# A change to a kernel

A Trainium2 kernel in raw Bass. Each change is traced through the code before it is run; then its result is given, and at the end why.

## The inputs

From the reference program:

~~~python
D_MODEL = 1024
BATCH = 1
SEQ = 256
DEPTH = 2
N_MIXERS = 2
N_LAYERS_A = (DEPTH + 1) // 2
N_LAYERS_B = DEPTH // 2
A_HEADS = 4
A_QK_DIM = D_MODEL // (2 * A_HEADS)
A_V_DIM = D_MODEL // A_HEADS
A_CHUNK = 128
A_HQ = A_HEADS * A_QK_DIM
A_HV = A_HEADS * A_V_DIM
A_IN_COLS = 2 * A_HQ + 2 * A_HV + 2 * A_HEADS
B_HEADS = 8
B_HEAD_DIM = D_MODEL // (2 * B_HEADS)
B_V_DIM = 2 * B_HEAD_DIM
B_ROT_DIM = B_HEAD_DIM // 4
ROPE_THETA = 500000.0
Q_BLOCK = 128
B_IN_COLS = 3 * D_MODEL
N_EXPERTS = 16
N_GROUPS = 4
EXPERTS_PER_GROUP = N_EXPERTS // N_GROUPS
TOP_K = 2
D_EXPERT = 512
MOE_BLOCK = 128
EPS = 1e-6
RW_HEADS = 8
RW_HEAD = 64
RW_DIM = RW_HEADS * RW_HEAD
RW_LORA_W = 64
RW_LORA_A = 64
RW_LORA_G = 128
RW_SPLITS = [RW_DIM, 2 * RW_DIM, 3 * RW_DIM, 3 * RW_DIM + RW_LORA_W,
             3 * RW_DIM + RW_LORA_W + RW_LORA_A]
SG_GROUPS = 4
SG_CHUNK = 128
SG_GROUP_DIM = 128
SG_DIM = SG_GROUPS * SG_GROUP_DIM
AB_IN_DIM = AB_SHIFT_DIM + 2 * SG_DIM
MLA_HEADS = 16
def setup_inputs(seed=0):
    out = dict(first_inputs(seed))
    for name, value in second_inputs(seed + 1).items():
        if name != "x":
            out[name + "_2"] = value
    return out
def setup_inputs(seed=0):
    import zlib
    import numpy as np
    out = dict(_drawn_inputs(seed))
    spreads = {}
    factors = {'a_h_norm': 3.146,
     'b_q_norm': 5.425,
     'b_k_norm': 7.773,
     'b_lam_k1': 2.699,
     'b_lam_k2': 3.351,
     'b_o_norm': 3.678,
     'rw_w2_2': 8.0,
     'rw_a0_2': 2.877,
     'rw_k_k_2': 8.0,
     'rw_k_a_2': 4.887,
     'rw_gn_g_2': 8.0,
     'rw_gn_b_2': 7.707,
     'sg_ln_g_2': 8.0,
     'sg_ln_b_2': 8.0,
     'sg_b_2': 2.749,
     'mla_q_norm_2': 8.0,
     'mla_kv_norm_2': 8.0,
     'moe_b_group_2': 8.0,
     'moe_b_expert_2': 8.0}
    for name, (base, spread) in spreads.items():
        noise = np.random.default_rng([zlib.crc32(name.encode()), seed]).standard_normal(out[name].shape)
        drawn = base * np.exp(spread * noise) if base else spread * noise
        out[name] = jnp.asarray(drawn.astype(out[name].dtype))
    for name, factor in factors.items():
        out[name] = (out[name] * factor).astype(out[name].dtype)
    return out
~~~

## The kernel

This version passes the check below. Parts that the changes do not touch are left out, as marked.

~~~python
from contextlib import ExitStack, contextmanager
import math
import numpy as np
import concourse.bass as bass
from concourse import mybir
F32 = mybir.dt.float32
I32 = mybir.dt.int32
ALU = mybir.AluOpType
ACT = mybir.ActivationFunctionType
AX_X = mybir.AxisListType.X
P = 128
D = 1024
KT = D // P
S = 256
TT = S // P
# ... lines 16 to 27 left out
RC = 32
# ... lines 29 to 76 left out
    names, at, parts = {}, 0, []
# ... lines 78 to 108 left out
def stage(nc, tag, names):
    names = names.split()
    with ExitStack() as held:
        sems = [held.enter_context(nc.semaphore(f"{tag}_{n}", num=STAGE_SEM0 + i)) for i, n in enumerate(names)]
        with nc.Block() as block:
            yield (block, *sems)
        nc.all_engine_barrier(sems_to_clear=range(STAGE_SEM0, STAGE_SEM0 + len(names)))
def linker(eng, sem):
    count = [0]
    def link(ins):
        count[0] += 1
        ins.then_inc(sem, 1)
        eng.wait_ge(sem, count[0])
    return link
def marker(eng, sem):
    count = [0]
    def mark(ins):
        count[0] += 1
        ins.then_inc(sem, 1)
        return count[0]
    def need(mark_no):
        eng.wait_ge(sem, mark_no)
    return mark, need
# ... lines 132 to 136 left out
        def sb(name, shape, dt=F32):
# ... lines 138 to 142 left out
        self.B = [self.big[:, i * BUF:(i + 1) * BUF] for i in range(NBUF)]
        self.PS = ctx.enter_context(nc.psum_tensor("PS", [P, 8, BANK], F32))
# ... lines 145 to 149 left out
        self.act_rows = sb("act_rows", [P, 512])
        self.ada_win = sb("ada_windows", [P, KT, 63])
        self.ada_ones = sb("ada_ones", [P, 63])
        self.ident = sb("ident", [P, P])
        self.ones = sb("ones", [P, P])
        self.ones64 = sb("ones64", [P, P])
# ... lines 156 to 162 left out
        at, _ = VCOL[name]
        return self.vec[:, at + j:at + j + w]
    def const(self, name):
        at, w = self.cnames[name]
        return self.consts[:, at:at + w]
    def row(self, name, j=0, w=None):
        at, ww = RCOL[name]
# ... lines 170 to 172 left out
        _, a, b = self.plan[u].shape
# ... lines 174 to 190 left out
    out, at = [], 0
# ... lines 192 to 197 left out
def project(C, tag, tiles, units, evict, on="act", nb=4, loads=(), late={}, late_evict=None,
            vector=None, vector_end=None, scalar_at={}, tensor_at={}):
# ... lines 200 to 202 left out
    for i, (u, _, _, _) in enumerate(tiles):
# ... lines 204 to 208 left out
        def _(sp):
            for dst, src in loads:
                sp.dma_start(dst, src).then_inc(landed, 16)
            C.refill(sp, u0, units)
            if loads:
                sp.wait_ge(landed, 16 * len(loads))
# ... lines 215 to 248 left out
            def _(act):
                evictions(act)
        else:
            @block.vector
            def _(dve):
                evictions(dve)
        if late or vector:
            @block.vector
            def _(dve):
                link = linker(dve, chain)
                if vector:
                    vector(dve, link, evicted, aside, reply, landed)
                for i in sorted(late):
                    dve.wait_ge(summed, i + 1)
                    late_evict(link, i, C.PS[0:tiles[i][2], i % nb, 0:tiles[i][3]]).then_inc(late_evicted, 1)
                if vector_end:
                    vector_end(dve, link, evicted)
    C.used += units
def cm_tiles(C, u, x, cols=None, m=P, kt=KT, at=0):
# ... lines 268 to 271 left out
def tm_tiles(C, u, x, kt=KT, cols=slice(None)):
# ... lines 273 to 275 left out
def norm(C, tag, src, groups, per, mat, n, eps, sq, out, post=None, affine=None, center=None, floor=None,
         setup=None, loads=(), before=None):
    nc = C.nc
    v = lambda x: x if len(x.shape) == 3 else x.rearrange("p (j t) -> p j t", t=S)
    src, sq = v(src), v(sq)
# ... lines 281 to 292 left out
            def _(sp):
                for dst, s in loads:
                    sp.dma_start(dst, s).then_inc(landed, 16)
                sp.wait_ge(landed, 16 * len(loads))
# ... lines 297 to 375 left out
def modulated_norm(C, tag, gain, shift, scale, loads=(), before=None):
# ... lines 377 to 384 left out
def layer_norm(C, tag, src, g, b, loads=(), before=None):
# ... lines 386 to 392 left out
        def _(act):
            nc.scalar.activation(C.small[:, 8:16], C.v("c", 0, 8), ACT.Silu).then_inc(silu, 1)
        @block.vector
        def _(dve):
            nc.vector.memset(C.ada_ones[:, :], 0.0).then_inc(cleared, 1)
            nc.vector.memset(C.ada_win[:, :, :], 0.0).then_inc(cleared, 1)
            dve.wait_ge(silu, 1)
            dve.wait_ge(cleared, 2)
            nc.vector.memset(C.ada_ones[:, 31:32], 1.0)
            nc.vector.tensor_copy(C.ada_win[:, :, 31:32], C.small[:, 8:16].unsqueeze(2))
def ada_unit(C, pe, at, u, last_u=23):
# ... lines 404 to 415 left out
        last = C.nc.vector.tensor_scalar(acc, w[:, k, :], c, None, ALU.mult) if k == 0 else \
# ... lines 417 to 420 left out
def ada_finish(C, tag, units=0, first=0, n=24):
    nc = C.nc
    u0 = C.used
    rows = C.B[8][:, 512:1024]
# ... lines 425 to 427 left out
            def _(sp):
                C.refill(sp, u0, units)
        @block.scalar
        def _(act):
            act.wait_ge(summed, 1)
            nc.scalar.copy(rows, C.PS[:, ADA_BANK, :]).then_inc(taken, 1)
        @block.tensor
        def _(pe):
            for u in range(units):
                ada_unit(C, pe, u0 + u, first + u, first + units - 1)
            nc.tensor.transpose(C.PS[:, 0, 0:P], C.ident[:, :], C.ident[:, :]).then_inc(summed, 1)
            pe.wait_ge(taken, 1)
            for j in range(4):
                last = nc.tensor.transpose(C.PS[:, 1, j * P:(j + 1) * P], rows[:, j * P:(j + 1) * P], C.ident[:, :])
            last.then_inc(turned, 1)
        @block.vector
        def _(dve):
            link = linker(dve, chain)
            dve.wait_ge(turned, 1)
            got = C.PS[:, 1, :].rearrange("p (j g u) -> p u j g", g=4, u=32)[:, first:first + n]
            m = C.mod[:, 4 * first:4 * (first + n)]
            link(nc.vector.tensor_reduce(m.rearrange("p (u j) -> p u j", j=4), got, AX_X, ALU.add))
            nc.vector.tensor_tensor(m, m, C.v("b_ada", 4 * first, 4 * n), ALU.add)
# ... lines 451 to 459 left out
def attention(C, tag, items, scale, causal, maps, scores, values, combine, buf, mask):
# ... lines 461 to 464 left out
    E = [buf[:, i * W:(i + 1) * W].rearrange("p (m k) -> p m k", m=maps) for i in range(4)]
    at = 4 * W
# ... lines 467 to 473 left out
    bank = lambda i, w0, w1: C.PS[:, first[i % ahead]:first[i % ahead] + maps, w0:w1]
    with stage(nc, tag, "chain scored limit expd probs transposed probs_T pv_done out") as (
# ... lines 476 to 511 left out
        def _(dve):
            mark, need = marker(dve, chain)
            for i in range(n + 2):
                j = i - 2
                if i < n:
                    nk = nks[i]
                    dve.wait_ge(scored, i + 1)
                    if causal:
                        diag = bank(i, (nk - 1) * P, nk * P)
                        masked = mark(nc.vector.tensor_tensor(diag, diag, mask.unsqueeze(1).to_broadcast([P, maps, P]), ALU.add))
# ... lines 522 to 597 left out
    at = [i for i, x in enumerate(ML_UNITS) if x == "w"]
# ... lines 599 to 615 left out
        for n, at in enumerate(fold_at):
# ... lines 617 to 650 left out
        def _(act):
            act.wait_ge(abs_z, 1)
            nc.scalar.activation(tmp, tmp, ACT.Exp, scale=-1.0).then_inc(log1p, 1)
            act.wait_ge(log1p, 1)
            nc.scalar.activation(tmp, tmp, ACT.Ln, bias=1.0).then_inc(log1p, 1)
            act.wait_ge(u_ready, 2)
            nc.scalar.activation(emt, emt, ACT.Exp)
        @block.sync
        def _(sp):
            C.refill(sp, a0, 2)
        @block.tensor
        def _(pe):
            for x in range(2):
                ada_unit(C, pe, a0 + x, 12 + x)
            pe.wait_ge(u_ready, 1)
            for tt in range(TT):
                last = nc.tensor.transpose(C.PS[:, 0, 4 * tt:4 * tt + 4], u[:, tt * P:(tt + 1) * P], C.ident[0:4, 0:4])
            last.then_inc(u_T, 1)
# ... lines 669 to 675 left out
        def _(sp):
            C.refill(sp, a0 + 2, 10)
# ... lines 678 to 735 left out
        def _(act):
            for h in range(4):
                act.wait_ge(clamped, h + 1)
                nc.scalar.activation(Dm[h % 2], Dm[h % 2], ACT.Exp).then_inc(expd, 1)
# ... lines 740 to 755 left out
def diff_attention(C):
# ... lines 757 to 761 left out
    rot, mask, inv = m[:, 0:P], m[:, P:2 * P], m[:, 256:257]
# ... lines 763 to 777 left out
    half = float(np.nextafter(np.float32(math.pi), np.float32(0)))
# ... lines 779 to 808 left out
    with ExitStack() as held:
        squared, square_sum, logged, root, normed, scaled, turned, roped = (
# ... lines 811 to 880 left out
def mla(C):
# ... lines 882 to 890 left out
    rot, mask = m[:, 0:P], m[:, P:2 * P]
# ... lines 892 to 961 left out
def cross_attention(C, tag, src, gain, bias):
# ... lines 963 to 978 left out
    means, squares = C.PS[:, 4, 0:S], C.PS[:, 5, 0:S]
    with ExitStack() as held:
        mean_sum, centered, squared, square_sum, logged, root, scaled, normed = (
# ... lines 982 to 1069 left out
def route(C, tag, M, X, hier):
    nc = C.nc
    E, G = M.E, 4
# ... lines 1073 to 1080 left out
        at = o[0]
# ... lines 1082 to 1084 left out
    tmp, h1, h2, mk, sel, gs = take(E), take(E), take(E), take(E), take(E), take(E)
    pair = take(24)
# ... lines 1087 to 1091 left out
    with stage(nc, tag, "chain logits sig chosen ranks ex") as (block, chain, logits, sig, chosen, ranks, ex):
# ... lines 1093 to 1127 left out
        def _(dve):
# ... lines 1129 to 1144 left out
            gt = gs[:, :, 0:G]
# ... lines 1146 to 1195 left out
    live, before, key, hit, one = (o1(i) for i in range(5))
# ... lines 1197 to 1214 left out
def build_pick(nc, M, e, done):
    for tt in range(TT):
        for x in range(2):
            col = bass.ds(e + x, 1)
# ... lines 1219 to 1230 left out
        last = nc.tensor.transpose(C.PS[0:w, 3, tt * P:(tt + 1) * P], M.pick_w[:, tt, 0:w], C.ident[:, :])
# ... lines 1232 to 1237 left out
def row_product(C, x, ws, bank, col=slice(None), ks=None):
# ... lines 1239 to 1253 left out
        last = nc.tensor.transpose(C.PS[:, bank, f * P:f * P + w], M.act[0:w, f * P:(f + 1) * P], C.ident[0:w, 0:w])
# ... lines 1255 to 1259 left out
        last = nc.tensor.matmul(C.PS[:, bank, j * S:(j + 1) * S], M.yg[0:w, d * P:(d + 1) * P], gT[0:w, :],
                                start=True, stop=True)
# ... lines 1262 to 1266 left out
def experts(C, tag, M, sources, halves):
# ... lines 1268 to 1272 left out
    with stage(nc, tag, names) as (block, picked, gathered, taken, first_done, gate_done, up_done, silu_done, act_ready, act_turned,
                                   actT_ready, down_done, y_taken, scattered, added, gT_moved, chain):
        @block.sync
        def _(sp):
            with sp.Fori(0, pairs - 1) as i:
                for j in range(6):
                    v = u0 + RING + j
                    src = sources[j // 2](2 * i + (2 + j % 2))
                    sp.wait_ge(C.slot_free[v % RING], i + v // RING)
                    sp.dma_start(C.unit(v), src).then_inc(C.slot_loaded[v % RING], 16)
            C.refill(sp, u0 + 6 * (pairs - 1), 6)
# ... lines 1284 to 1325 left out
        def _(act):
            act.wait_ge(gathered, 1)
            take_gathered(C, M, P, taken)
            with act.Fori(0, pairs) as p:
# ... lines 1330 to 1341 left out
                for half in range(2):
                    act.wait_ge(down_done, 2 * p + (half + 1))
                    if half:
                        for j in range(4, 6):
                            act.sem_inc(C.freed(u0 + j), 1)
                    nc.scalar.copy(M.yg[:, half * 512:(half + 1) * 512], C.PS[:, 5 + half, :]).then_inc(y_taken, 1)
        @block.vector
        def _(dve):
            build_pick(nc, M, 0, picked)
            nc.vector.memset(M.gT, 0.0).then_inc(y_taken, 1)
            nc.vector.memset(M.yg, 0.0).then_inc(y_taken, 1)
            nc.vector.memset(M.yacc, 0.0).then_inc(added, 1)
            list_left(C, M, linker(dve, chain))
            with dve.Fori(0, pairs) as p:
# ... lines 1356 to 1359 left out
                for j in range(2, 4):
                    dve.sem_inc(C.freed(u0 + j), 1)
# ... lines 1362 to 1370 left out
def experts_left(C, tag, M, loads, gate, up):
    nc = C.nc
    names = "gate_in up_in down_in picked gathered taken gate_done silu_done act_ready act_turned actT_ready down_done y_taken scattered added"
    with stage(nc, tag, names) as (block, gate_in, up_in, down_in, picked, gathered, taken, gate_done, silu_done, act_ready, act_turned,
# ... lines 1375 to 1383 left out
        def _(sp):
            def body(n):
                e = entry(sp, 1, n, M.E - 1)
                parts = [(dst, src(e)) for dst, src in loads]
                sp.wait_ge(down_done, n + 1)
                for (dst, src), loaded in zip(parts, (gate_in, up_in, down_in)):
                    sp.dma_start(dst, src).then_inc(loaded, 16)
            blocks(sp, body)
        @block.tensor
        def _(pe):
            pe.sem_inc(down_done, 1)
            def body(n):
# ... lines 1396 to 1398 left out
                pe.wait_ge(taken, n + 1)
# ... lines 1400 to 1408 left out
                row_product(C, M.actT, [M.ow_down], 6, slice(512, 1024)).then_inc(down_done, 1)
                pe.wait_ge(y_taken, n + 1)
# ... lines 1411 to 1415 left out
        def _(act):
            def body(n):
# ... lines 1418 to 1425 left out
                nc.scalar.copy(M.yg[0:64, :], C.PS[0:64, 5:7, :].rearrange("p b n -> p (b n)")).then_inc(y_taken, 1)
            blocks(act, body)
        @block.vector
        def _(dve):
            dve.sem_inc(added, 1)
            def body(n):
                e, first = entry(dve, 1, n, M.E - 1), entry(dve, 9, n, S - 64)
                for tt in range(TT):
                    col = bass.ds(e, 1)
# ... lines 1435 to 1452 left out
def moe1(C, tag, l):
# ... lines 1454 to 1457 left out
    src = (lambda e: gu[e, :, 0:4, :], lambda e: gu[e, :, 4:8, :], lambda e: dn[e])
# ... lines 1459 to 1466 left out
def moe2(C, tag, l):
# ... lines 1468 to 1471 left out
    src = (lambda e: g[e], lambda e: u[e], lambda e: d[e])
# ... lines 1473 to 1479 left out
def mixer_ab_loads(C):
    t = C.t
    W, w2, g2 = C.B[3], C.B[9][:, 0:512], C.B[9][:, 512:1024]
    Hf = C.H[:, :, :].rearrange("p j t -> p (j t)")
# ... lines 1484 to 1489 left out
def mixer_ab(C, close):
    nc = C.nc
    B = C.B
    half = lambda b, i: tiles3(b, 4 * i, 4)
# ... lines 1494 to 1570 left out
    A, G = half(B[3], 0), half(B[3], 1)
# ... lines 1572 to 1581 left out
    KK, BV = half(B[5], 0), half(B[5], 1)
    K2, E = half(B[6], 0), half(B[6], 1)
    At, Bt, Kt, Rt = half(B[7], 0), half(B[7], 1), half(B[8], 0), half(B[8], 1)
    RN = half(B[8], 1)
    BON = A
    flat = lambda x: x.rearrange("p j t -> p (j t)")
    PC = C.small[:, 32:64].rearrange("p (j c) -> p j c", j=4)
    def decays(dve, link, evicted, aside, reply, landed):
# ... lines 1590 to 1592 left out
        link(nc.vector.memset(flat(E).rearrange("p (n c) -> p n c", c=RC)[:, :, 0:1], 0.0))
        dve.wait_ge(evicted, 4)
        link(nc.vector.tensor_scalar(LW, LW, -math.exp(-0.5), None, ALU.mult))
        link(nc.vector.tensor_tensor_scan(flat(CS), flat(E), flat(LW), 0.0, ALU.mult, ALU.add))
        nc.vector.tensor_tensor(LW, CS, LW, ALU.subtract)
        dve.wait_ge(evicted, 8)
        for j in range(4):
            last = nc.vector.tensor_scalar(K2[:, j, :], A[:, j, :], 1.0, C.v("rw_k_a_2", j), ALU.subtract, ALU.mult)
        link(last)
        link(nc.vector.scalar_tensor_tensor(K2, K2, 1.0, k, ALU.add, ALU.mult))
        for j in range(4):
            nc.vector.scalar_tensor_tensor(E[:, j, :], r[:, j, :], C.v("rw_r_k_2", j), K2[:, j, :], ALU.mult, ALU.mult)
    project(C, "rw_lora", tiles, 0, evict, vector=decays)
    def post(link, b):
        w = slice(2 * b, 2 * b + 2)
# ... lines 1608 to 1613 stand in the diff
        @block.tensor
        def _(pe):
            for j in range(4):
# ... lines 1617 to 1623 stand in the diff
                    for j in range(4):
                        last = nc.tensor.transpose(C.PS[:, 2 + 2 * n + tt, j * P:(j + 1) * P],
                                                   src[:, j, tt * P:(tt + 1) * P], C.ident[:, :])
                last.then_inc(turned, 1)
        @block.scalar
        def _(act):
            nc.scalar.activation(Bt, CS, ACT.Exp, scale=-1.0).then_inc(expd, 1)
            nc.scalar.activation(Rt, CS, ACT.Exp).then_inc(expd, 1)
            nc.scalar.activation(At, LW, ACT.Exp).then_inc(expd, 1)
            act.wait_ge(expd, 3)
            for n, dst in enumerate((Vtok, Btok, Ktok)):
                act.wait_ge(turned, n + 1)
                nc.scalar.copy(dst, C.PS[:, 2 + 2 * n:4 + 2 * n, :])
        @block.vector
        def _(dve):
# ... lines 1639 to 1650 stand in the diff
    OT, NT = m8(B[1][:, 0:1024]), m8(B[1][:, 1024:2048])
    X0 = m8(B[9][:, 0:1024])
# ... lines 1653 to 1839 stand in the diff
        link(last)
    def post(link, b):
        w = slice(2 * b, 2 * b + 2)
        for j in range(2 * b, 2 * b + 2):
            last = nc.vector.scalar_tensor_tensor(YI[:, j, :], YI[:, j, :], C.v("rw_gn_g_2", j), RN[:, j, :], ALU.mult, ALU.mult)
        link(last)
        link(nc.vector.tensor_tensor(YI[:, w, :], YI[:, w, :], BON[:, w, :], ALU.add))
        nc.vector.tensor_tensor(MIX[:, w, :], YI[:, w, :], G[:, w, :], ALU.mult)
    norm(C, "rw_gn", YT, 4, 1, C.ones64[:, :], 64, GN_EPS_COL, B[7][:, 0:1024], RN, post, center=YI, setup=setup)
    T = tiles3(B[0])
    project(C, "ab_out", cm_tiles(C, 0, MIX) + cm_tiles(C, 1, MIX), 2, add_alpha(C, T), on="dve",
            loads=cross_attention_loads(C))
    return T
def weight_plan(t):
# ... lines 1854 to 1878 left out
def two_blocks(nc, t, cnames, out):
    with ExitStack() as ctx:
        C = Chip(nc, t, ctx, cnames)
        C.plan = weight_plan(t)
        with stage(nc, "start", "landed") as (block, landed):
            @block.sync
            def _(sp):
                small = [(C.vec[:, :], t["vec"]), (C.ident[:, :], C.const("ident")), (C.ones[:, :], C.const("ones")),
                         (C.ones64[:, :], C.const("ones64")), (C.X[:, :, :], t["x_T"])] + mlstm_loads(C)
                for dst, src in small:
                    sp.dma_start(dst, src).then_inc(landed, 16)
                for v in range(RING):
                    C.load(sp, v)
                sp.wait_ge(landed, 16 * len(small))
            @block.vector
            def _(dve):
                for col, value in ((EPS_COL, EPS), (LN_EPS_COL, LN_EPS), (GN_EPS_COL, GN_EPS), (ONE_COL, 1.0)):
                    nc.vector.memset(C.small[:, col:col + 1], value)
# ... lines 1897 to 1916 left out
            def _(sp):
                sp.dma_start(out, C.X[:, :, :]).then_inc(stored, 16)
                sp.wait_ge(stored, 16)
def column(a):
    return np.ascontiguousarray(np.asarray(a, np.float32).reshape(-1, P).T)
def lay_out(x):
# ... lines 1923 to 1934 left out
    rows = []
# ... lines 1936 to 1971 left out
~~~

## The check

Each version is built for the chip and then run in the instruction-level simulator with its race detector on. The run must end, and the outputs must be finite and agree with the reference within bounds. A version can fail by a data race, a semaphore race, a deadlock, NaN or inf, wrong values, a read of memory that it has not written, or a refusal by the build. The simulator fills memory that was never written with NaN and refuses most reads of bytes that still belong to an earlier tile.

## Change 1, to the kernel above

~~~diff
--- before.py
+++ after.py
@@ -1608,6 +1608,9 @@
         link(nc.vector.tensor_tensor(KK[:, w, :], KK[:, w, :], RN[:, w, :], ALU.mult))
         nc.vector.tensor_tensor(BV[:, w, :], KK[:, w, :], A[:, w, :], ALU.mult)
     norm(C, "rw_kkn", KK, 4, 1, C.ones64[:, :], 1, None, At, RN, post, floor=1e-12)
+    Bs, Ks = BV, K2
+    by_chunk = lambda x: x.rearrange("p j (c u) -> p j c u", u=RC)
+    to_end = PC.unsqueeze(3).to_broadcast([P, 4, S // RC, RC])
     Btok, Ktok = (B[4][:, i * 1024:(i + 1) * 1024].rearrange("p (t c) -> p t c", t=TT) for i in range(2))
     Htok, Vtok = (B[2][:, i * 1024:(i + 1) * 1024].rearrange("p (t c) -> p t c", t=TT) for i in range(2))
     with stage(nc, "rw_scale", "chain expd bonus made turned") as (block, chain, expd, bonus, made, turned):
@@ -1617,7 +1620,7 @@
                 last = nc.tensor.matmul(C.PS[:, j // 2, (j % 2) * S:(j % 2 + 1) * S], C.ones64[:, :], E[:, j, :],
                                         start=True, stop=True)
             last.then_inc(bonus, 1)
-            for n, src in enumerate((v, Bt, Kt)):
+            for n, src in enumerate((v, Bs, Ks)):
                 if n:
                     pe.wait_ge(made, n)
                 for tt in range(TT):
@@ -1639,12 +1642,15 @@
             link = linker(dve, chain)
             dve.wait_ge(expd, 1)
             link(nc.vector.tensor_tensor(Kt, K2, Bt, ALU.mult))
-            nc.vector.tensor_tensor(Bt, BV, Bt, ALU.mult).then_inc(made, 2)
+            link(nc.vector.tensor_tensor(Bt, BV, Bt, ALU.mult))
+            dve.wait_ge(expd, 2)
+            link(nc.vector.tensor_copy(PC, by_chunk(Rt)[:, :, :, RC - 1]))
+            nc.vector.tensor_tensor(by_chunk(Bs), by_chunk(Bt), to_end, ALU.mult).then_inc(made, 1)
+            nc.vector.tensor_tensor(by_chunk(Ks), by_chunk(Kt), to_end, ALU.mult).then_inc(made, 1)
             dve.wait_ge(bonus, 1)
             nc.vector.tensor_tensor(BON, C.PS[:, 0:2, :].rearrange("p b (h t) -> p (b h) t", t=S), v, ALU.mult)
+            nc.vector.tensor_tensor(Rt, r, Rt, ALU.mult)
             dve.wait_ge(expd, 3)
-            link(nc.vector.tensor_copy(PC, flat(Rt).rearrange("p (j c u) -> p j c u", j=4, u=RC)[:, :, :, RC - 1]))
-            nc.vector.tensor_tensor(Rt, r, Rt, ALU.mult)
             nc.vector.scalar_tensor_tensor(At, At, -1.0, KK, ALU.mult, ALU.mult)
     m8 = lambda x: x.rearrange("p (h c) -> p h c", c=P)
     UM, UT = m8(B[0][:, 0:1024]), m8(B[0][:, 1024:2048])
@@ -1653,187 +1659,277 @@
     Hf = C.H[:, :, :].rearrange("p j t -> p (j t)")
     WT = m8(Hf[:, 0:1024])
     masks = [Hf[:, 1024 + i * P:1024 + (i + 1) * P] for i in range(5)]
-    m_d, m_dT, m_oT, m_ltT, m_leT = (x.unsqueeze(1).to_broadcast([P, 8, P]) for x in masks)
-    ident8 = C.ident[:, :].unsqueeze(1).to_broadcast([P, 8, P])
+    m_d, m_dT, m_oT, m_ltT, m_leT = (x.unsqueeze(1).to_broadcast([P, 4, P]) for x in masks)
+    ident4 = C.ident[:, :].unsqueeze(1).to_broadcast([P, 4, P])
     MB, MK = (b.rearrange("p (t h c) -> p t h c", t=TT, h=8) for b in (B[5], B[6]))
-    GT = At
+    Gtok = [C.act_rows[:, :], B[9][:, 0:512]]
     Y, Zs = UM, UT
-    def bank8(b):
-        return C.PS[:, b:b + 2, :].rearrange("p b (h c) -> p (b h) c", c=P)
-    for tb in range(TT):
-        tc = slice(tb * P, (tb + 1) * P)
-        rows = [(slice(64 * (i // 4), 64 * (i // 4) + 64), i % 4) for i in range(8)]
-        hcol = [slice(P * (i % 4) + 64 * (i // 4), P * (i % 4) + 64 * (i // 4) + 64) for i in range(8)]
-        def products(pe, bank, lhs, rhs):
-            for i, (rw, pair) in enumerate(rows):
-                last = nc.tensor.matmul(bank8(bank)[:, i, :], lhs[rw, pair, tc], rhs[rw, pair, tc], start=True, stop=True)
-            return last
-        def each(bank, lhs, rhs):
-            for i in range(8):
-                last = nc.tensor.matmul(bank8(bank)[:, i, 0:rhs.shape[2]], lhs[:, i, :], rhs[:, i, :], start=True, stop=True)
-            return last
-        with stage(nc, f"rw_mat{tb}", "chain product masked turned") as (block, chain, product, masked, turned):
-            @block.tensor
-            def _(pe):
-                products(pe, 0, Bt, At).then_inc(product, 1)
-                products(pe, 2, At, Bt).then_inc(product, 1)
-                products(pe, 4, Kt, At).then_inc(product, 1)
-                products(pe, 6, Bt, Rt).then_inc(product, 1)
-                pe.wait_ge(masked, 1)
-                products(pe, 0, Kt, Rt).then_inc(product, 1)
-                pe.wait_ge(masked, 2)
-                for j in range(4):
-                    last = nc.tensor.transpose(C.PS[:, 2, j * P:(j + 1) * P], At[:, j, tc], C.ident[:, :])
-                last.then_inc(turned, 1)
-                pe.wait_ge(masked, 3)
-                for i in range(8):
-                    last = nc.tensor.matmul(C.PS[:, 4, i * 64:(i + 1) * 64], NT[:, i, :], Vtok[:, tb, hcol[i]], start=True, stop=True)
-                last.then_inc(turned, 1)
-            @block.vector
-            def _(dve):
-                link = linker(dve, chain)
-                dve.wait_ge(product, 1)
-                link(nc.vector.tensor_tensor(UT, bank8(0), m_dT, ALU.mult))
-                link(nc.vector.tensor_tensor(OT, bank8(0), m_oT, ALU.mult))
-                dve.sem_inc(masked, 1)
-                dve.wait_ge(product, 2)
-                link(nc.vector.tensor_tensor(UM, bank8(2), m_d, ALU.mult))
-                dve.sem_inc(masked, 1)
-                dve.wait_ge(product, 3)
-                link(nc.vector.tensor_tensor(NT, bank8(4), m_ltT, ALU.mult))
-                dve.sem_inc(masked, 1)
-                link(nc.vector.tensor_tensor(WT, UT, ident8, ALU.add))
-                dve.wait_ge(product, 5)
-                link(nc.vector.tensor_tensor(MB[:, tb, :, :], bank8(6), m_leT, ALU.mult))
-                link(nc.vector.tensor_tensor(MK[:, tb, :, :], bank8(0), m_leT, ALU.mult))
-            @block.scalar
-            def _(act):
-                act.wait_ge(turned, 1)
-                for hh in range(2):
-                    nc.scalar.copy(X0[:, 4 * hh:4 * hh + 4, 0:64],
-                                   C.PS[:, 2, :].rearrange("p (j c) -> p j c", c=P)[:, :, 64 * hh:64 * hh + 64])
-                act.wait_ge(turned, 2)
-                nc.scalar.copy(X0[:, :, 64:128], C.PS[:, 4, :].rearrange("p (i c) -> p i c", c=64))
-        with stage(nc, f"rw_inv{tb}", "chain squared grown taken taken_T applied solved gturned") as (
-                block, chain, squared, grown, taken, taken_T, applied, solved, gturned):
-            @block.tensor
-            def _(pe):
-                for n in range(3):
-                    if n:
-                        pe.wait_ge(taken_T, n)
-                    last = each(0, UT, UM)
-                    if n < 2:
-                        last = each(2, UM, UT)
-                    last.then_inc(squared, 1)
-                    pe.wait_ge(taken, n + 1)
-                    if n:
-                        pe.wait_ge(grown, n)
-                    each(4, UM, WT).then_inc(applied, 1)
-                pe.wait_ge(grown, 3)
-                each(0, WT, X0).then_inc(applied, 1)
-                pe.wait_ge(solved, 2)
-                each(2, OT, Y).then_inc(applied, 1)
-                pe.wait_ge(solved, 4)
-                each(4, WT, Zs).then_inc(applied, 1)
-                pe.wait_ge(solved, 5)
-                gt = X0.rearrange("p h c -> p (h c)")
-                for j in range(4):
-                    last = nc.tensor.transpose(C.PS[:, 6, j * P:(j + 1) * P], gt[:, j * P:(j + 1) * P], C.ident[:, :])
-                last.then_inc(gturned, 1)
-            @block.scalar
-            def _(act):
-                for n in range(3):
-                    act.wait_ge(squared, n + 1)
-                    if n:
-                        act.wait_ge(applied, n)
-                    nc.scalar.copy(UM, bank8(0)).then_inc(taken, 1)
-                for n, (dst, b) in enumerate(((Y, 0), (Zs, 2))):
-                    act.wait_ge(applied, 4 + n)
-                    nc.scalar.copy(dst[:, 0:4, :], bank8(b)[:, 0:4, :]).then_inc(solved, 1)
-                act.wait_ge(gturned, 1)
-                nc.scalar.copy(GT[:, :, tc], C.PS[:, 6, :].rearrange("p (j c) -> p j c", c=P))
-            @block.vector
-            def _(dve):
-                link = linker(dve, chain)
-                for n in range(3):
-                    if n < 2:
-                        dve.wait_ge(squared, n + 1)
-                        if n:
-                            dve.wait_ge(applied, n)
-                        nc.vector.tensor_copy(UT, bank8(2)).then_inc(taken_T, 1)
-                    dve.wait_ge(applied, n + 1)
-                    link(nc.vector.tensor_tensor(WT, WT, bank8(4), ALU.add))
-                    dve.sem_inc(grown, 1)
-                for n, (dst, b) in enumerate(((Y, 0), (Zs, 2))):
-                    dve.wait_ge(applied, 4 + n)
-                    nc.vector.tensor_copy(dst[:, 4:8, :], bank8(b)[:, 4:8, :]).then_inc(solved, 1)
-                dve.wait_ge(applied, 6)
-                g = X0.rearrange("p h c -> p (h c)")[:, 0:512].rearrange("p (j x c) -> p x j c", x=2, c=64)
-                hh = Htok[:, tb, :].rearrange("p (j x c) -> p x j c", x=2, c=64)
-                for x in range(2):
-                    ys, ps = Y[:, 4 * x:4 * x + 4, :], bank8(4)[:, 4 * x:4 * x + 4, :]
-                    link(nc.vector.tensor_tensor(g[:, x], ys[:, :, 0:64], ps[:, :, 0:64], ALU.add))
-                    link(nc.vector.tensor_tensor(hh[:, x], ys[:, :, 64:128], ps[:, :, 64:128], ALU.add))
-                dve.sem_inc(solved, 1)
-    ST = B[0][:, 0:512].rearrange("p (j c) -> p j c", c=P)
-    TMP = B[0][:, 512:1024].rearrange("p (j c) -> p j c", c=P)
-    DEC = B[0][:, 1024:1536].rearrange("p (j c) -> p j c", c=P)
-    YT, YI = half(B[1], 0), half(B[1], 1)
-    bd = C.ones64[:, :].unsqueeze(1).to_broadcast([P, 4, P])
-    ps4 = lambda b, rw=slice(0, P): C.PS[rw, b, :].rearrange("p (j c) -> p j c", c=P)
-    with stage(nc, "rw_seq", "chain state read sa update shown intra") as (block, chain, state, read, sa, update, shown, intra):
+    NC = S // RC
+    PCc = PC.rearrange("p j c -> p c j")
+    hcol = [slice(P * (i % 4) + 64 * (i // 4), P * (i % 4) + 64 * (i // 4) + 64) for i in range(8)]
+    rows = [(slice(64 * (i // 4), 64 * (i // 4) + 64), i % 4) for i in range(8)]
+    hs = [slice(0, 4), slice(4, 8)]
+    def bank(b):
+        return C.PS[:, b, :].rearrange("p (h c) -> p h c", c=P)
+    names = ("chain product ut um ot w_begun nt mb mk squared taken applied grown turned x0_ready solved finished")
+    with stage(nc, "rw_tri", names) as (block, chain, product, ut, um, ot, w_begun, nt, mb, mk, squared, taken, applied, grown,
+                                        turned, x0_ready, solved, finished):
+        bk = lambda tb, b: (b - 2 * tb) % 8
         @block.tensor
         def _(pe):
-            for c in range(S // RC):
-                tb, at = divmod(c * RC, P)
-                rw = slice(at, at + RC)
-                col = slice(c * RC, (c + 1) * RC)
-                pe.wait_ge(state, c + 1)
+            def products(tb, b, lhs, rhs):
+                tc = slice(tb * P, (tb + 1) * P)
                 for j in range(4):
-                    last = nc.tensor.matmul(ps4(0, rw)[:, j, :], GT[:, j, col], ST[:, j, :], start=True, stop=True)
-                last.then_inc(read, 1)
+                    for g in range(2):
+                        rw, pair = rows[4 * g + j]
+                        last = nc.tensor.matmul(bank(bk(tb, b) + g)[:, j, :], lhs[rw, pair, tc], rhs[rw, pair, tc],
+                                                start=True, stop=True)
+                        if j == 3:
+                            last.then_inc(product, 1)
+            def each(tb, b, g, lhs, rhs):
                 for j in range(4):
-                    jc = slice(j * P, (j + 1) * P)
-                    nc.tensor.matmul(ps4(1)[:, j, :], Ktok[rw, tb, jc], Vtok[rw, tb, jc], start=(j == 0), stop=False)
-                pe.wait_ge(sa, c + 1)
+                    last = nc.tensor.matmul(bank(bk(tb, b) + g)[:, j, :], lhs[:, 4 * g + j, :], rhs[:, 4 * g + j, :],
+                                            start=True, stop=True)
+                return last
+            def squares(tb, n):
+                for g in range(2):
+                    if n == 0:
+                        pe.wait_ge(ut, 2 * tb + g + 1)
+                        pe.wait_ge(um, 2 * tb + g + 1)
+                    else:
+                        pe.wait_ge(taken, 10 * tb + 4 * n - 2 + 2 * g)
+                    if n < 2:
+                        last = each(tb, 2, g, UM, UT)
+                    if n == 0:
+                        pe.wait_ge(ot, 2 * tb + g + 1)
+                    each(tb, 0, g, UT, UM).then_inc(squared, 1)
+            def applications(tb, n):
+                for g in range(2):
+                    pe.wait_ge(taken, 10 * tb + (9 + g if n == 2 else 4 * n + 1 + 2 * g))
+                    if n == 0:
+                        pe.wait_ge(nt, 2 * tb + g + 1)
+                        pe.wait_ge(w_begun, 2 * tb + g + 1)
+                    else:
+                        pe.wait_ge(grown, 6 * tb + 2 * n - 1 + g)
+                    each(tb, 4, g, UM, WT).then_inc(applied, 1)
+            def core(tb):
+                squares(tb, 0)
+                applications(tb, 0)
+                squares(tb, 1)
+                pe.wait_ge(mb, 2 * tb + 2)
+                products(tb, 6, Kt, Rt)
+                applications(tb, 1)
+                squares(tb, 2)
+                pe.wait_ge(mk, 2 * tb + 2)
                 for j in range(4):
-                    jc = slice(j * P, (j + 1) * P)
-                    last = nc.tensor.matmul(ps4(1)[:, j, :], Btok[rw, tb, jc], Htok[rw, tb, jc], start=False, stop=(j == 3))
-                last.then_inc(update, 1)
-                for j in range(4):
-                    last = nc.tensor.matmul(C.PS[:, 2 + j // 2, (j % 2) * S + c * RC:(j % 2) * S + (c + 1) * RC],
-                                            ST[:, j, :], Rt[:, j, col], start=True, stop=True)
-                last.then_inc(shown, 1)
-            for tb in range(TT):
+                    last = nc.tensor.transpose(C.PS[:, bk(tb, 6), j * P:(j + 1) * P], At[:, j, tb * P:(tb + 1) * P], C.ident[:, :])
+                last.then_inc(turned, 1)
                 for i in range(8):
-                    o = C.PS[64 * (i // 4):64 * (i // 4) + 64, 4 + (i % 4) // 2, ((i % 4) % 2) * S + tb * P:((i % 4) % 2) * S + (tb + 1) * P]
-                    hc = slice(P * (i % 4) + 64 * (i // 4), P * (i % 4) + 64 * (i // 4) + 64)
-                    nc.tensor.matmul(o, Htok[:, tb, hc], MB[:, tb, i, :], start=True, stop=False)
-                    last = nc.tensor.matmul(o, Vtok[:, tb, hc], MK[:, tb, i, :], start=False, stop=True)
-            last.then_inc(intra, 1)
+                    last = nc.tensor.matmul(C.PS[:, bk(tb, 6) + 1, i * 64:(i + 1) * 64], NT[:, i, :], Vtok[:, tb, hcol[i]],
+                                            start=True, stop=True)
+                last.then_inc(turned, 1)
+                applications(tb, 2)
+                pe.wait_ge(x0_ready, 3 * tb + 3)
+                for g in range(2):
+                    pe.wait_ge(grown, 6 * tb + 5 + g)
+                    each(tb, 0, g, WT, X0).then_inc(applied, 1)
+            def across(tb):
+                for g in range(2):
+                    pe.wait_ge(solved, 4 * tb + 1 + g)
+                    each(tb, 2, g, OT, Y).then_inc(applied, 1)
+            def back(tb):
+                for g in range(2):
+                    pe.wait_ge(solved, 4 * tb + 3 + g)
+                    each(tb, 4, g, WT, Zs).then_inc(applied, 1)
+            products(0, 0, Bt, At)
+            products(0, 2, At, Bt)
+            products(0, 4, Kt, At)
+            products(0, 6, Bt, Rt)
+            core(0)
+            products(1, 0, Bt, At)
+            across(0)
+            products(1, 2, At, Bt)
+            back(0)
+            products(1, 4, Kt, At)
+            pe.wait_ge(finished, 2)
+            products(1, 6, Bt, Rt)
+            core(1)
+            across(1)
+            back(1)
         @block.vector
         def _(dve):
-            link = linker(dve, chain)
-            link(nc.vector.memset(ST, 0.0))
-            dve.sem_inc(state, 1)
-            for c in range(S // RC):
-                tb, at = divmod(c * RC, P)
-                rw = slice(at, at + RC)
-                dve.wait_ge(read, c + 1)
-                link(nc.vector.tensor_tensor(Htok[rw, tb, :], Htok[rw, tb, :], C.PS[rw, 0, :], ALU.add))
-                dve.sem_inc(sa, 1)
-                decay = PC[:, :, c:c + 1].to_broadcast([P, 4, P])
-                nc.vector.tensor_tensor(TMP, ST, decay, ALU.mult)
-                link(nc.vector.tensor_tensor(DEC, bd, decay, ALU.mult))
-                dve.wait_ge(update, c + 1)
-                link(nc.vector.tensor_tensor(DEC, ps4(1), DEC, ALU.mult))
-                dve.wait_ge(shown, c + 1)
-                link(nc.vector.tensor_tensor(ST, TMP, DEC, ALU.add))
-                dve.sem_inc(state, 1)
-            dve.wait_ge(intra, 1)
-            t4 = lambda b: C.PS[:, b:b + 2, :].rearrange("p b (h t) -> p (b h) t", t=S)
-            link(nc.vector.tensor_copy(YT, t4(4)))
-            link(nc.vector.tensor_tensor(YT, YT, t4(2), ALU.add))
+            mark, need = marker(dve, chain)
+            for tb in range(TT):
+                def masked(src, b, g, mask, dst, done):
+                    dve.wait_ge(product, 10 * tb + b + g + 1)
+                    nc.vector.tensor_tensor(dst, bank(bk(tb, min(b, 6)) + g), mask, ALU.mult).then_inc(done, 1)
+                def grow(n):
+                    for g in range(2):
+                        dve.wait_ge(applied, 12 * tb + 2 * n + g + 1)
+                        nc.vector.tensor_tensor(WT[:, hs[g], :], WT[:, hs[g], :], bank(bk(tb, 4) + g), ALU.add).then_inc(grown, 1)
+                for g in range(2):
+                    masked(Bt, 0, g, m_dT, UT[:, hs[g], :], ut)
+                    masked(At, 2, g, m_d, UM[:, hs[g], :], um)
+                    masked(Bt, 0, g, m_oT, OT[:, hs[g], :], ot)
+                for g in range(2):
+                    masked(Kt, 4, g, m_ltT, NT[:, hs[g], :], nt)
+                for g in range(2):
+                    masked(Bt, 6, g, m_leT, MB[:, tb, hs[g], :], mb)
+                grow(0)
+                for g in range(2):
+                    masked(Kt, 8, g, m_leT, MK[:, tb, hs[g], :], mk)
+                grow(1)
+                grow(2)
+                for n, (dst, b) in enumerate(((Y, 0), (Zs, 2))):
+                    dve.wait_ge(applied, 12 * tb + 8 + 2 * n)
+                    dve.wait_ge(solved, 4 * tb + 2 * n + 1)
+                    nc.vector.tensor_copy(dst[:, hs[1], :], bank(bk(tb, b) + 1)).then_inc(solved, 1)
+                gt = Gtok[tb].rearrange("p (j x c) -> p x j c", x=2, c=64)
+                ht = Htok[:, tb, :].rearrange("p (j x c) -> p x j c", x=2, c=64)
+                for g in range(2):
+                    dve.wait_ge(applied, 12 * tb + 11 + g)
+                    ys, ps = Y[:, hs[g], :], bank(bk(tb, 4) + g)
+                    nc.vector.tensor_tensor(gt[:, g], ys[:, :, 0:64], ps[:, :, 0:64], ALU.add)
+                    last = mark(nc.vector.tensor_tensor(ht[:, g], ys[:, :, 64:128], ps[:, :, 64:128], ALU.add))
+                    need(last)
+                    dve.sem_inc(finished, 1)
+        @block.gpsimd
+        def _(pool):
+            for tb in range(TT):
+                for g in range(2):
+                    pool.wait_ge(ut, 2 * tb + g + 1)
+                    nc.gpsimd.tensor_tensor(WT[:, hs[g], :], UT[:, hs[g], :], ident4, ALU.add).then_inc(w_begun, 1)
+        @block.scalar
+        def _(act):
+            for tb in range(TT):
+                for n in range(3):
+                    for g in range(2):
+                        act.wait_ge(squared, 6 * tb + 2 * n + g + 1)
+                        nc.scalar.copy(UM[:, hs[g], :], bank(bk(tb, 0) + g)).then_inc(taken, 1)
+                        if n == 0:
+                            act.wait_ge(w_begun, 2 * tb + g + 1)
+                        if n < 2:
+                            nc.scalar.copy(UT[:, hs[g], :], bank(bk(tb, 2) + g)).then_inc(taken, 1)
+                act.wait_ge(turned, 2 * tb + 1)
+                for g in range(2):
+                    nc.scalar.copy(X0[:, hs[g], 0:64], bank(bk(tb, 6))[:, :, 64 * g:64 * g + 64]).then_inc(x0_ready, 1)
+                act.wait_ge(turned, 2 * tb + 2)
+                nc.scalar.copy(X0[:, :, 64:128], C.PS[:, bk(tb, 6) + 1, :].rearrange("p (i c) -> p i c", c=64)).then_inc(x0_ready, 1)
+                for n, (dst, b) in enumerate(((Y, 0), (Zs, 2))):
+                    act.wait_ge(applied, 12 * tb + 7 + 2 * n)
+                    nc.scalar.copy(dst[:, hs[0], :], bank(bk(tb, b))).then_inc(solved, 1)
+    MT = B[0].rearrange("p (t q j k) -> p t q j k", t=TT, q=4, j=4)
+    US = B[1].rearrange("p (t q j v) -> p t q j v", t=TT, q=4, j=4)
+    DG = B[7].rearrange("p (c j k) -> p c j k", c=NC, j=4)
+    DGt = B[7].rearrange("p (t q j k) -> p t q j k", t=TT, q=4, j=4)
+    unit = Hf[:, 0:64]
+    YT, YI = half(B[8], 0), half(B[1], 1)
+    half_rows = [slice(0, 64), slice(64, 128)]
+    names = "chain united diagonal added_u made_m u_taken m_taken extra r_ready stepped state shown y_taken"
+    with stage(nc, "rw_seq", names) as (block, chain, united, diagonal, added_u, made_m, u_taken, m_taken, extra, r_ready, stepped,
+                                        state, shown, y_taken):
+        @block.tensor
+        def _(pe):
+            for src, dst in ((Ktok, Vtok), (Btok, Htok)):
+                for tb in range(TT):
+                    for j in range(4):
+                        for x in range(2):
+                            hc = hcol[4 * x + j]
+                            for q in range(4):
+                                rw = slice(RC * q, RC * (q + 1))
+                                last = nc.tensor.matmul(C.PS[half_rows[x], 4 + q, tb * S + j * 64:tb * S + (j + 1) * 64],
+                                                        src[rw, tb, hc], dst[rw, tb, hc],
+                                                        start=(src is Ktok and tb == 0 and j == 0), stop=(src is Btok))
+            last.then_inc(added_u, 1)
+            for tb in range(TT):
+                for j in range(4):
+                    for x in range(2):
+                        hc = hcol[4 * x + j]
+                        for q in range(4):
+                            rw = slice(RC * q, RC * (q + 1))
+                            last = nc.tensor.matmul(C.PS[half_rows[x], q, tb * S + j * 64:tb * S + (j + 1) * 64],
+                                                    Gtok[tb][rw, hc], Btok[rw, tb, hc], start=True, stop=True)
+            last.then_inc(made_m, 1)
+            pe.wait_ge(u_taken, 4)
+            for tb in range(TT):
+                for j in range(4):
+                    for x in range(2):
+                        last = nc.tensor.matmul(C.PS[half_rows[x], 6 + j // 2, (j % 2) * S + tb * P:(j % 2) * S + (tb + 1) * P],
+                                                Gtok[tb][:, hcol[4 * x + j]], MB[:, tb, 4 * x + j, :], start=True, stop=True)
+            last.then_inc(extra, 1)
+            pe.wait_ge(m_taken, 4)
+            def within(tb, j):
+                for src, m in ((Htok, MB), (Vtok, MK)):
+                    for x in range(2):
+                        nc.tensor.matmul(C.PS[half_rows[x], 2 * x + j // 2, (j % 2) * S + tb * P:(j % 2) * S + (tb + 1) * P],
+                                         src[:, tb, hcol[4 * x + j]], m[:, tb, 4 * x + j, :],
+                                         start=(src is Htok and tb == 0 and j % 2 == 0), stop=False)
+            def show(c):
+                t, q = divmod(c - 1, 4)
+                for j in range(4):
+                    for x in range(2):
+                        at = (j % 2) * S + c * RC
+                        last = nc.tensor.matmul(C.PS[half_rows[x], 2 * x + j // 2, at:at + RC], US[half_rows[x], t, q, j, :],
+                                                Rt[half_rows[x], j, c * RC:(c + 1) * RC], start=False, stop=True)
+                return last
+            for c in range(1, NC - 1):
+                t, q = divmod(c, 4)
+                t0, q0 = divmod(c - 1, 4)
+                for x in range(2):
+                    if c > 1:
+                        pe.wait_ge(state, 2 * (c - 1) - 1 + x)
+                    for j in range(4):
+                        last = nc.tensor.matmul(C.PS[half_rows[x], 4 + x, (c % 2) * S + j * 64:(c % 2) * S + (j + 1) * 64],
+                                                MT[half_rows[x], t, q, j, :], US[half_rows[x], t0, q0, j, :], start=True, stop=True)
+                    last.then_inc(stepped, 1)
+                if c <= 4:
+                    for j in range(2):
+                        within((c - 1) // 2, 2 * ((c - 1) % 2) + j)
+                else:
+                    if c == 5:
+                        pe.wait_ge(r_ready, 2)
+                    for d in range(3):
+                        show(3 * (c - 5) + d + 1) if 3 * (c - 5) + d + 1 < c else None
+            pe.wait_ge(state, 2 * (NC - 2))
+            for c in range(5, NC):
+                last = show(c)
+            last.then_inc(shown, 1)
+        @block.scalar
+        def _(act):
+            act.wait_ge(added_u, 1)
+            for q in range(4):
+                nc.scalar.copy(US[:, :, q, :, :], C.PS[:, 4 + q, :].rearrange("p (t j v) -> p t j v", t=TT, j=4)).then_inc(u_taken, 1)
+            act.wait_ge(shown, 1)
+            nc.scalar.copy(YT[64:128, :, :], C.PS[64:128, 2:4, :].rearrange("p b (j t) -> p (b j) t", t=S))
+        @block.gpsimd
+        def _(pool):
+            nc.gpsimd.tensor_tensor(unit, C.ident[:, 0:64], C.ident[:, 64:128], ALU.add).then_inc(united, 1)
+            pool.wait_ge(united, 1)
+            nc.gpsimd.tensor_tensor(DG, unit.unsqueeze(1).unsqueeze(1).to_broadcast([P, NC, 4, 64]),
+                                    PCc.unsqueeze(3).to_broadcast([P, NC, 4, 64]), ALU.mult).then_inc(diagonal, 1)
+        @block.vector
+        def _(dve):
+            dve.wait_ge(diagonal, 1)
+            dve.wait_ge(made_m, 1)
+            for q in (1, 2, 3, 0):
+                nc.vector.tensor_tensor(MT[:, :, q, :, :], C.PS[:, q, :].rearrange("p (t j k) -> p t j k", t=TT, j=4),
+                                        DGt[:, :, q, :, :], ALU.add).then_inc(m_taken, 1)
+            dve.wait_ge(u_taken, 4)
+            for c in range(1, NC - 1):
+                t, q = divmod(c, 4)
+                for x in range(2):
+                    dve.wait_ge(stepped, 2 * (c - 1) + x + 1)
+                    s = US[half_rows[x], t, q, :, :]
+                    nc.vector.tensor_tensor(s, s, C.PS[half_rows[x], 4 + x, (c % 2) * S:(c % 2 + 1) * S].rearrange(
+                        "p (j v) -> p j v", v=64), ALU.add).then_inc(state, 1)
+                if c == 1:
+                    dve.wait_ge(extra, 1)
+                if c <= 2:
+                    b = c - 1
+                    nc.vector.tensor_tensor(Rt[:, 2 * b:2 * b + 2, :], Rt[:, 2 * b:2 * b + 2, :],
+                                            C.PS[:, 6 + b, :].rearrange("p (j t) -> p j t", t=S), ALU.add).then_inc(r_ready, 1)
+            dve.wait_ge(shown, 1)
+            nc.vector.tensor_copy(YT[0:64, :, :], C.PS[0:64, 0:2, :].rearrange("p b (j t) -> p (b j) t", t=S))
     def setup(link):
         for j in range(4):
             last = nc.vector.tensor_scalar(BON[:, j, :], BON[:, j, :], C.v("rw_gn_b_2", j), None, ALU.add)
~~~

### Trace

1. Hunks in order.
- `rw_scale` setup: new names `Bs, Ks = BV, K2` (B[5], B[6]), `by_chunk`, `to_end` (from PC).
- `rw_scale` tensor loop: transposes `(v, Bs, Ks)` instead of `(v, Bt, Kt)`.
- `rw_scale` vector: PC copied earlier, end-scaled Bs and Ks written, `made` raised by 1 twice.
- Triangular part: `rw_mat{tb}` and `rw_inv{tb}` merged into `rw_tri`, 17 semaphores, banks rotated by `bk`, WT begun on gpsimd, `Gtok` in `act_rows` and B[9].
- `rw_seq`: chunk matrices MT (B[0]), chunk states US (B[1]), DG (B[7]), YT moved to B[8] half 0, output accumulated in banks 0 to 3.

2. `rw_scale`. `expd` has only ScalarE increments, so values 1, 2, 3 mean Bt, Rt, At. Kt and Bt are linked, then `expd` 2 is awaited, PC is linked, and Bs, Ks follow. Does overwriting BV or K2 lose data still needed? Kt and Bt have consumed them, and both are linked. `made` 1 means Bs and 2 means Ks; TensorE waits `made, n` with n=1 for Bs and n=2 for Ks. `Rt = r*Rt` comes after the linked PC copy. Sizes: `by_chunk` is [P,4,8,32], and so is `to_end`. This closes.

3. `rw_tri` counts. `products` raises `product` twice per call, five calls per tb, so 10 per tb; `masked` waits `10*tb+b+g+1`, with b=8 giving 9 and 10. `squared` is 6 per tb. `taken` is UM1, UT2, UM3, UT4, then 5 to 8, then 9, 10. `squares` n=1 waits 2 and 4, n=2 waits 6 and 8; `applications` waits 1, 3; 5, 7; 9, 10. `applied` is 6 + 2 + 2 + 2 = 12 per tb. `grown` is 6. All match.

4. `rw_tri` banks. tb=0 uses 0, 2, 4, 6; tb=1 maps b=0, 2, 4, 6 to 6, 0, 2, 4. `products(1,0)` writes 6 and 7 after `x0_ready` 3. `products(1,2)` writes 0 and 1 after `solved` 2 in `across(0)`. `products(1,4)` writes 2 and 3 after `solved` 4. `products(1,6)` writes 4 and 5 after `finished` 2. Row halves go to separate banks b and b+1, so no two row tiles meet in a bank.

5. SBUF reuse in `rw_tri`. UT is overwritten by ScalarE only after `w_begun`, so gpsimd has read it. gpsimd writes WT for tb=1 after `ut` 3, and VectorE raises that after `applied` 12. `Gtok[1]` overlays X0 half 0, written after `applied` 23, behind the last X0 matmuls at 20. This closes.

6. `solved` has two incrementing engines. Y half 0 on ScalarE waits `applied` 7; Y half 1 on VectorE waits `applied` 8 and `solved` 1. `across` g=0 needs only `solved` 1 and raises `applied` to 9. ScalarE then copies Zs half 0 at `applied` 9 and raises `solved`. Can that come before VectorE's Y half 1? Nothing orders the two: the wait `solved` 2 for g=1 could be met by Zs half 0. On the likely schedule VectorE starts as soon as `solved` is 1, while ScalarE's rival copy must first await four fp32 matmuls and then do its own copy, so the intended increment arrives first. This is a possible semaphore race, not one every schedule shows.

7. `rw_seq` start. Chunk q uses row tile q and bank 4+q (U) or q (M), so row tiles never share a bank. For U, `start` is true only for Ktok, tb=0, j=0, once per bank and row half. The PSUM page of the Trainium skill says that clears the bits of the whole bank on the written quadrants, so other columns overwrite first and Btok then adds. The bits are correct.

8. MT and DG. `DG` is 8*4*64 = 2048 columns of B[7], whose At and Bt are dead. gpsimd waits `united` before reading `unit`; VectorE waits `diagonal` and `made_m`. All gpsimd operands are in SBUF. This closes.

9. State loop, c = 1 to 6. `stepped` reaches 12 and `state` 12. At c=2, TensorE waits `state` 1 and 2; at c=6, 9 and 10. Bank 4+x is rewritten only after the VectorE read of that half. The final wait `2*(NC-2)` = 12 is met. Banks 6 and 7 for `extra` follow `u_taken` 4, and `r_ready` 2 guards Rt. No deadlock.

10. `within` runs at c=1 to 4, after `m_taken` 4. Its first write in each output bank half has `start` true (j=0 and j=2, tb=0, Htok), and the rest accumulate or overwrite on clear bits. By c=4 every column has its bits set.

11. `show` calls, `start=False`. At c=5, `3*(c-5)+d+1` gives 1, 2, 3, all below 5: shown. At c=6 it gives 4, 5, 6; the test `< c` admits 4 and 5. So `show(5)` is issued inside the loop. After the loop, `for c in range(5, NC)` issues 5, 6, 7. Is `show(5)` harmless twice? It writes columns 160 to 191 of each head with `US[.., t=1, q=0, ..]` times Rt, and the bits there are already set by `within`. A matmul without the first flag adds where the bit is set, so the contribution is added twice. No `start` or overwrite intervenes.

12. Effect. The carried state's contribution for tokens 160 to 191 is doubled, while the within-chunk terms are counted once. US chunk 4 holds the state accumulated over earlier chunks, generally nonzero. The group norm divides by a spread but does not undo a wrong mixture of two terms, and `rw_gn_g_2` is scaled by 8. Values stay finite.

13. The tail: ScalarE reads banks 2 and 3 on rows 64 to 127, VectorE banks 0 and 1 on rows 0 to 63, after `shown`. YT lies in B[8] half 0, apart from Rt in half 1. No fault here.

14. Weighing. The doubled `show(5)` is in the code whatever the schedule and, if reached, gives finite wrong values. The loose `solved` count in step 6 comes earlier in the run, and could be reported first if the detector judges all possible orders; its actual timing favours the intended order. The forecast is wrong values, with a semaphore race as the alternative.

Verdict before the run: it gives wrong values (chance of passing: 4 in 100).

### Result

The version failed with a semaphore race.

~~~text
SemaphoreRace: Activation (I-6015) increments semaphore 215:rw_tri_solved from 2 to 3 and is not ordered after PE (I-5691)'s wait for it >= 2, which can be met by DVE (I-5911) (incremented it to 2) and also by this update: on hardware the wait may pass after either.
~~~

## Why change 1 failed

Another version passed the same check. Against the failing version (the hunks that bear on the fault; 2 others are left out):

~~~diff
--- before.py
+++ after.py
@@ -1671,9 +1671,9 @@
     hs = [slice(0, 4), slice(4, 8)]
     def bank(b):
         return C.PS[:, b, :].rearrange("p (h c) -> p h c", c=P)
-    names = ("chain product ut um ot w_begun nt mb mk squared taken applied grown turned x0_ready solved finished")
+    names = ("chain product ut um ot w_begun nt mb mk squared taken applied grown turned x0_ready solved_a solved_d finished")
     with stage(nc, "rw_tri", names) as (block, chain, product, ut, um, ot, w_begun, nt, mb, mk, squared, taken, applied, grown,
-                                        turned, x0_ready, solved, finished):
+                                        turned, x0_ready, solved_a, solved_d, finished):
         bk = lambda tb, b: (b - 2 * tb) % 8
         @block.tensor
         def _(pe):
@@ -1735,11 +1735,11 @@
                     each(tb, 0, g, WT, X0).then_inc(applied, 1)
             def across(tb):
                 for g in range(2):
-                    pe.wait_ge(solved, 4 * tb + 1 + g)
+                    pe.wait_ge((solved_a, solved_d)[g], 2 * tb + 1)
                     each(tb, 2, g, OT, Y).then_inc(applied, 1)
             def back(tb):
                 for g in range(2):
-                    pe.wait_ge(solved, 4 * tb + 3 + g)
+                    pe.wait_ge((solved_a, solved_d)[g], 2 * tb + 2)
                     each(tb, 4, g, WT, Zs).then_inc(applied, 1)
             products(0, 0, Bt, At)
             products(0, 2, At, Bt)
@@ -1782,12 +1782,13 @@
                 grow(2)
                 for n, (dst, b) in enumerate(((Y, 0), (Zs, 2))):
                     dve.wait_ge(applied, 12 * tb + 8 + 2 * n)
-                    dve.wait_ge(solved, 4 * tb + 2 * n + 1)
-                    nc.vector.tensor_copy(dst[:, hs[1], :], bank(bk(tb, b) + 1)).then_inc(solved, 1)
+                    nc.vector.tensor_copy(dst[:, hs[1], :], bank(bk(tb, b) + 1)).then_inc(solved_d, 1)
                 gt = Gtok[tb].rearrange("p (j x c) -> p x j c", x=2, c=64)
                 ht = Htok[:, tb, :].rearrange("p (j x c) -> p x j c", x=2, c=64)
                 for g in range(2):
                     dve.wait_ge(applied, 12 * tb + 11 + g)
+                    if g == 0:
+                        dve.wait_ge(solved_a, 2 * tb + 2)
                     ys, ps = Y[:, hs[g], :], bank(bk(tb, 4) + g)
                     nc.vector.tensor_tensor(gt[:, g], ys[:, :, 0:64], ps[:, :, 0:64], ALU.add)
                     last = mark(nc.vector.tensor_tensor(ht[:, g], ys[:, :, 64:128], ps[:, :, 64:128], ALU.add))
@@ -1817,7 +1818,7 @@
                 nc.scalar.copy(X0[:, :, 64:128], C.PS[:, bk(tb, 6) + 1, :].rearrange("p (i c) -> p i c", c=64)).then_inc(x0_ready, 1)
                 for n, (dst, b) in enumerate(((Y, 0), (Zs, 2))):
                     act.wait_ge(applied, 12 * tb + 7 + 2 * n)
-                    nc.scalar.copy(dst[:, hs[0], :], bank(bk(tb, b))).then_inc(solved, 1)
+                    nc.scalar.copy(dst[:, hs[0], :], bank(bk(tb, b))).then_inc(solved_a, 1)
     MT = B[0].rearrange("p (t q j k) -> p t q j k", t=TT, q=4, j=4)
     US = B[1].rearrange("p (t q j v) -> p t q j v", t=TT, q=4, j=4)
     DG = B[7].rearrange("p (c j k) -> p c j k", c=NC, j=4)
@@ -1891,7 +1893,7 @@
                     for d in range(3):
                         show(3 * (c - 5) + d + 1) if 3 * (c - 5) + d + 1 < c else None
             pe.wait_ge(state, 2 * (NC - 2))
-            for c in range(5, NC):
+            for c in range(6, NC):
                 last = show(c)
             last.then_inc(shown, 1)
         @block.scalar
~~~

The fault is in `rw_tri`, where ScalarE and VectorE share the counter `solved`.

For tb=0, `across` waits `4 * tb + 1 + g`, so g=1 waits for 2. That is meant to cover Y half 0 (ScalarE) and Y half 1 (VectorE). But g=0 needs only `solved` 1 and raises `applied` to 9, which releases ScalarE's Zs half 0 copy and its increment. Nothing places that update after the `solved` >= 2 wait. If it precedes VectorE's update, the value is 2 while Y half 1 is unwritten. The message names this wait, VectorE's update to 2 and ScalarE's from 2 to 3.

The other three counts for tb=0 are exact: VectorE itself waits 1 and 3, and 4 is the total.

The repair splits the counter into `solved_a` and `solved_d`, with one incrementing engine each, and `across` g=1 waits `solved_d`. This cures the fault.

The rule comes from the message. The Trainium skill's architecture page says engines are ordered only through semaphores. In the bad order a chip could read stale Y, and `products(1, 2, At, Bt)` could write bank 1 during VectorE's copy, a bank collision by the PSUM page. Whether a chip reaches that order was not run.

The trace in hindsight. Step 6 found the exact pair, then discounted it: "the intended increment arrives first". It assumed likely durations decide the matter, though no wait orders ScalarE's Zs update against the `solved` 2 wait. The final step therefore ranked `show(5)` higher, although `rw_tri` precedes `rw_seq` and a checker that judges order stops there.

Step 3 said "All match" without tabulating `solved`. Step 4 relied on it: "`products(1,2)` writes 0 and 1 after `solved` 2" takes 2 to mean that both Y copies are done. The printed lines allow 2 from ScalarE's two updates, leaving VectorE's read of bank 1 open.

Steps 11 and 12 named a second fault. The loop shows chunks 1 to 5 and the tail shows 5, 6, 7, so 5 is added twice. The passing version lacks it: its tail is `range(6, NC)`. The failing run stopped earlier, so its numerical effect was not run.

To carry over. When two engines increment one semaphore, list for each wait every set of increments that can reach its value, including those released by work before the wait. An unordered substitute fails this check however unlikely its timing.
